# A change to a kernel

A Trainium2 kernel in Tile. Each change is traced through the code before it is run; then its result is given, and at the end why.

## The inputs

From the reference program:

~~~python
D_MODEL = 1024
BATCH = 1
SEQ = 512
DEPTH = 1
CHUNK = 64
EPS = 1e-6
POOL_WINDOWS = (2, 4, 8, 16)
POOL_WIDTH = D_MODEL
POOL_GROUP = POOL_WIDTH // len(POOL_WINDOWS)
LRU_WIDTH = D_MODEL
LRU_BLOCKS = 16
LRU_BLOCK = LRU_WIDTH // LRU_BLOCKS
CONV_WIDTH = 4
LRU_C = 8.0
SB_HEADS = 8
SB_HEAD_DIM = 128
SB_WIDTH = SB_HEADS * SB_HEAD_DIM
Q_BLOCK = 128
N_BRANCH = 3
IN_COLS = POOL_WIDTH + LRU_WIDTH + 3 * SB_WIDTH + N_BRANCH * D_MODEL
D_FF = ((8 * D_MODEL + 3 * 256 - 1) // (3 * 256)) * 256
kernel_name = "hybrid_pool_rglru_stickbreak_block"
_drawn_inputs = setup_inputs
def setup_inputs(seed: int = 0) -> dict:
    key = jax.random.key(seed)
    ks = jax.random.split(key, 24)
    f32 = jnp.float32
    nrm = lambda k, shape, s: jax.random.normal(k, shape, f32) * s
    u = jax.random.uniform(ks[13], (DEPTH, LRU_WIDTH), f32, minval=0.9, maxval=0.999)
    p = u ** (1.0 / LRU_C)
    lru_lambda = jnp.log(p) - jnp.log1p(-p)
    return {
        "x": nrm(ks[0], (BATCH, SEQ, D_MODEL), 1.0),
        "norm_mix": 1.0 + nrm(ks[1], (DEPTH, D_MODEL), 0.02),
        "w_in": nrm(ks[2], (DEPTH, D_MODEL, IN_COLS), D_MODEL ** -0.5),
        "b_gate": nrm(ks[3], (DEPTH, N_BRANCH * D_MODEL), 0.01),
        "w_pool": nrm(ks[4], (DEPTH, len(POOL_WINDOWS), POOL_GROUP, POOL_GROUP), POOL_GROUP ** -0.5),
        "pool_scale": 1.0 + nrm(ks[5], (DEPTH, POOL_WIDTH), 0.1),
        "conv_w": nrm(ks[6], (DEPTH, CONV_WIDTH, LRU_WIDTH), CONV_WIDTH ** -0.5),
        "conv_b": nrm(ks[7], (DEPTH, LRU_WIDTH), 0.01),
        "w_rg": nrm(ks[8], (DEPTH, LRU_BLOCKS, LRU_BLOCK, LRU_BLOCK), LRU_BLOCK ** -0.5),
        "b_rg": nrm(ks[9], (DEPTH, LRU_WIDTH), 0.01),
        "w_ig": nrm(ks[10], (DEPTH, LRU_BLOCKS, LRU_BLOCK, LRU_BLOCK), LRU_BLOCK ** -0.5),
        "b_ig": nrm(ks[11], (DEPTH, LRU_WIDTH), 0.01),
        "lru_lambda": lru_lambda,
        "q_norm": 1.0 + nrm(ks[14], (DEPTH, SB_HEAD_DIM), 0.02),
        "k_norm": 1.0 + nrm(ks[15], (DEPTH, SB_HEAD_DIM), 0.02),
        "w_branch": nrm(ks[16], (DEPTH, N_BRANCH, D_MODEL, D_MODEL), D_MODEL ** -0.5),
        "w_out": nrm(ks[17], (DEPTH, D_MODEL, D_MODEL), D_MODEL ** -0.5),
        "norm_ffn": 1.0 + nrm(ks[18], (DEPTH, D_MODEL), 0.02),
        "w_ffn_gate": nrm(ks[19], (DEPTH, D_MODEL, D_FF), D_MODEL ** -0.5),
        "w_ffn_up": nrm(ks[20], (DEPTH, D_MODEL, D_FF), D_MODEL ** -0.5),
        "w_ffn_down": nrm(ks[21], (DEPTH, D_FF, D_MODEL), D_FF ** -0.5),
    }
def setup_inputs(seed=0):
    import zlib
    import numpy as np
    out = dict(_drawn_inputs(seed))
    spreads = {}
    factors = {'norm_mix': 3.849,
     'b_gate': 8.0,
     'b_rg': 56.405,
     'b_ig': 48.043,
     'q_norm': 8.0,
     'k_norm': 8.0,
     'norm_ffn': 4.571,
     'conv_b': 6.204}
    for name, (base, spread) in spreads.items():
        noise = np.random.default_rng([zlib.crc32(name.encode()), seed]).standard_normal(out[name].shape)
        drawn = base * np.exp(spread * noise) if base else spread * noise
        out[name] = __import__('jax').numpy.asarray(drawn.astype(out[name].dtype))
    for name, factor in factors.items():
        out[name] = (out[name] * factor).astype(out[name].dtype)
    return out
~~~

## The kernel

This version passes the check below. Parts that the changes do not touch are left out, as marked.

~~~python
from contextlib import ExitStack, nullcontext
import concourse.bass as bass
import concourse.tile as tile
from concourse import mybir
from concourse.masks import make_identity
from concourse._compat import with_exitstack
F32 = mybir.dt.float32
F32R = mybir.dt.float32r
BF16 = mybir.dt.bfloat16
AF = mybir.ActivationFunctionType
ALU = mybir.AluOpType
AX = mybir.AxisListType
# ... lines 13 to 15 left out
D = 1024
KT = D // P
# ... lines 18 to 21 left out
HD = 128
# ... lines 23 to 30 left out
H = S // 2
# ... lines 32 to 53 left out
def layer_kernel(ctx: ExitStack, tc: tile.TileContext, x, xt, vecs, w_in, w_qkv7, w_gate7, w_pool, w_rg, w_ig,
# ... lines 55 to 103 left out
    def split_w(raw, shape, n):
# ... lines 105 to 109 left out
        with tc.high_priority(60):
            act(hi, raw, AF.Copy)
            los.append(dve.tensor_tensor(lo, raw, hi.bitcast(F32), ALU.subtract).ins)
        return hi, lo
    def add_direct(key, src, a, b):
        def make(n):
            raw = wp.tile([P, a, b], F32, tag="raw", name="raw" + n)
            raws.append(nc.sync.dma_start(raw, src).ins)
            return split_w(raw, [P, a, b], n)
        specs.append((key, make))
    def add_chunk256(key, ap, c0):
        add_direct(key + (0,), cols(ap, 0, 4, c0, 256), 4, 256)
        add_direct(key + (1,), cols(ap, 4, 4, c0, 256), 4, 256)
# ... lines 123 to 153 left out
    def add_seven(un, nm, i):
        u, pieces, shape = UNITS[un]
        last = i == pieces - 1
        def make(n):
# ... lines 158 to 166 left out
            if last:
                if un < 3:
                    seven_load(un + 1, {"S1": ("21",), "S3": ("11",), "S4": ("12",), "22": ("22",)}.get(nm, ()))
                elif un == 3 and nm == "11":
                    with tc.issue_after(add.ins):
                        seven_load(un + 1, ("21", "11"))
                elif un == 3:
                    seven_load(un + 1, {"12": ("12",), "S2": ("22",)}.get(nm, ()))
            return parts
        specs.append((("seven", u, nm, i), make))
    def add_then(f):
        specs[-1] = (specs[-1][0], lambda n, make=specs[-1][1]: (make(n), f())[0])
    for n in range(4):
        add_direct(("first", n), cols(w_in, 2 * n, 2, 5120, 512), 2, 512)
    for c in range(2, 4):
        add_gate(0, c)
    for n in (0, 1, 2, 4, 3, 5, 6, 7):
        if n < 4:
            add_lru(n)
        else:
            add_gate(1, n - 4)
    add_then(lambda: seven_load(0, ("21", "11", "12", "22")))
    for n, (u, pieces, _) in enumerate(UNITS):
        for nm in ORDER:
            for i in range(pieces):
                add_seven(n, nm, i)
    for c in POOL:
        add_pool(c)
    for br in BRANCHES[:2]:
        for c in range(4):
            add_branch(br, c)
    BORDER = ((0, "11"), (0, "S1"), (1, "S1"), (0, "S2"), (0, "12"), (0, "S3"), (1, "11"),
              (0, "S4"), (1, "S2"), (0, "22"), (1, "12"), (1, "S4"), (1, "S3"), (1, "22"))
    BY, BX = {}, {}
    BNEXT = {"11": ("21", BY), "S1": ("11", BX), "S2": ("12", BX)}
    def bsrc(u, nm):
        return w_br7[u, CH[nm], KH[nm]]
    def add_branch7(u, nm):
        def make(n):
            if nm in ("12", "22"):
                t = wp.tile([P, 2, 4, P], F32, tag="raw", name="raw" + n)
                nc.sync.dma_start(t, bsrc(u, nm))
            else:
                t = (BY if nm in ("11", "S3") else BX)[u]
            parts = split_w(t, [P, 2, 4, P], n)
            if nm in BNEXT:
                m, buf = BNEXT[nm]
                nc.gpsimd.dma_start(buf[u], bsrc(u, m), accum_op=ALU.add)
            return parts
        specs.append((("b7", u, nm), make))
    for u, nm in BORDER:
        add_branch7(u, nm)
    for c, half in ((0, 0), (1, 0), (0, 1), (1, 1), (2, 0), (2, 1), (3, 0), (3, 1)):
        add_direct(("out", c, half), cols(w_out, 4 * half, 4, c * 256, 256), 4, 256)
    for c in range(NDIRECT):
        add_chunk256(("fg", c), w_fg, c * 256)
        add_chunk256(("fu", c), w_fu, c * 256)
    n_before_down = len(specs)
    for e in range(2):
        add_direct(("fd", e), cols(w_fd, 0, 2, e * 512, 512), 2, 512)
    ready = {}
    state = {"i": 1, "stop": n_before_down, "many": True}
    def emit_next():
        i = state["i"]
        if i >= len(specs):
            return
        state["i"] = i + 1
        key, make = specs[i]
        with tc.high_priority((320 if key[:2] == ("seven", 2) else AHEAD) if i > 6 else 0):
            ready[key] = make(str(i))
    def weights(*key):
        while key not in ready:
            emit_next()
        while len(ready) < 3 and state["i"] < state["stop"]:
            emit_next()
        return ready.pop(key)
    def mm3(ps, lh, ll, rh, rl, start, stop, skip=False, b=H):
# ... lines 244 to 250 stand in the diff
            for k in range(4):
                for n, (a, b) in enumerate(((0, 0), (0, 1), (1, 0))):
                    nc.tensor.matmul(o, a_[a][:, w, k, :], il2(b_[b][:, k, :]),
                                     start=first and n == k == 0,
                                     stop=last and n == 2 and k == 3, skip_group_check=True)
    vt = cst.tile([P, NV], F32, tag="vt", name="vt")
    def vcol(name, i=0):
        o = VOFF[name] + i
        return vt[:, o:o + 1]
    warm = cst.tile([P, P], BF16, tag="warm", name="warm")
    dve.memset(warm, 1.0)
    idn = cst.tile([P, P], F32, tag="idn", name="idn")
    make_identity(nc, idn)
    ones = cst.tile([P, P], F32, tag="ones", name="ones")
    nc.gpsimd.memset(ones, 1.0)
    mhalf = cst.tile([P, 32], F32, tag="mhalf", name="mhalf")
    nc.gpsimd.memset(mhalf, -0.5)
    def rsqrt(y, ms, n, sfx, t=None, eng=dve):
        if t is None:
            t = cst.tile([P] + list(n), F32, tag="rsq" + sfx[0], name="rsq" + sfx, bufs=2)
        e = mhalf[:, 0:n[0]] if len(n) == 1 else mhalf[:, 0:8].rearrange("p (a b) -> p a b", a=2)
        nc.gpsimd.tensor_tensor(t, ms, e, ALU.pow)
        eng.tensor_tensor(y, t, t, ALU.mult)
        eng.tensor_tensor(y, y, ms, ALU.mult)
        eng.tensor_scalar(y, y, -0.5, 1.5, ALU.mult, ALU.add)
        eng.tensor_tensor(y, y, t, ALU.mult)
    merged = []
    pairs = []
    bg = []
    abg = []
    def nothing():
        pass
    def tick(n=1):
        for _ in range(n):
            if abg:
                abg.pop(0)()
            for _ in range(1 + (len(bg) > 8 and "many" in state)):
                if bg:
                    bg.pop(0)()
    def half_chunk(pss, key, half, rhs, nticks, lo_last=False):
        wh, wl = weights(*key, half)
        if lo_last:
            for lo in range(2):
                for j in range(2):
                    for k in range(4 * half, 4 * half + 4):
                        for w, r in (((wl, 0),) if lo else ((wh, 0), (wh, 1))):
                            nc.tensor.matmul(pss[j], w[:, k % 4, j * P:(j + 1) * P], il(rhs[k][r]),
                                             start=k == 0 and not lo and r == 0,
                                             stop=k == KT - 1 and bool(lo))
            return
        if key == ("br", BRANCHES[0], 0):
            for j in range(2):
                cs = slice(j * P, (j + 1) * P)
                for r in range(2):
                    for k in range(4 * half, 4 * half + 4):
                        for w in ((wh,) if r else (wh, wl)):
                            nc.tensor.matmul(pss[j], w[:, k % 4, cs], il(rhs[k][r]),
                                             start=k == r == 0 and w is wh,
                                             stop=k == KT - 1 and r == 1)
                tick(nticks)
            return
        for j in range(2):
# ... lines 313 to 320 stand in the diff
        if pool is None:
            return [pmm.tile([P, S], F32, tag="mm", name=nm + f"_{j}") for j in range(2)]
        t = pool.tile([P, 2, S], F32, tag="mm", name=nm)
        return t if pair else [t[:, j, :] for j in range(2)]
    def chan_chunk(key, rhs, nticks=0, pool=None, pair=False):
        pss = chunk_psum(key, pool, pair)
        for half in range(2):
            half_chunk(pss if type(pss) is list else [pss[:, j, :] for j in range(2)], key, half, rhs,
                       nticks)
        return pss
    def merge(br, c, pss, gts):
        for j in range(2):
            if br == BRANCHES[0]:
                if j == 0:
                    pair = mp.tile([P, 2, S], F32, tag="m", name=f"m{c}")
                    pairs.append(pair)
                m = pair[:, j, :]
                dve.scalar_tensor_tensor(two(m), two(gts[j]), 1.0, in_order(pss[j]), ALU.add, ALU.mult)
                merged.append(m)
            else:
                m = merged[2 * c + j]
                dve.scalar_tensor_tensor(two(gts[j]), two(gts[j]), 1.0, in_order(pss[j]), ALU.add, ALU.mult)
                dve.tensor_tensor(m, m, gts[j], ALU.add)
    qd = {(t, i): dr.tile([S, 512], F32, tag=f"qd{t}{i}", name=f"qd{t}{i}")
          for t in range(3) for i in range(2)}
    gd = {(br, c): dr.tile([2 * P, S], F32, tag=f"gd{br}{c}", name=f"gd{br}{c}")
          for br in range(2) for c in range(4)}
    gd2 = {(cc, j): dr.tile([P, 2, S], F32, tag=f"gd2{cc}{j}", name=f"gd2{cc}{j}")
           for cc in range(2) for j in range(2)}
    yd = [[dr.tile([P, 4, S], F32R, tag=f"yd{p_}{i}", name=f"yd{p_}{i}") for i in range(2)]
          for p_ in "hl"]
    HH = [hp.tile([P, 4, S], F32R, tag=f"HH{i}", name=f"HH{i}") for i in range(2)]
    HL = [hp.tile([P, 4, S], F32R, tag=f"HL{i}", name=f"HL{i}") for i in range(2)]
    hn = [(HH[k // 4][:, k % 4, :], HL[k // 4][:, k % 4, :]) for k in range(KT)]
    qrs = cst.tile([P, 2, 4, 8], F32, tag="qrs", name="qrs")
    qss = cst.tile([P, 4, 8], F32, tag="qss", name="qss")
    invpos = cst.tile([P, 16], F32, tag="invpos", name="invpos")
    qg = cst.tile([P, 1], F32, tag="qg", name="qg")
    cpos = cst.tile([P, 8], F32, tag="cpos", name="cpos")
    cneg = cst.tile([P, 8], F32, tag="cneg", name="cneg")
    bhalf = cst.tile([P, 16], F32, tag="bhalf", name="bhalf")
    brg = cst.tile([P, 8], F32, tag="brg", name="brg")
    with ExitStack() as first:
        ap0 = first.enter_context(tc.tile_pool(name="ap0", bufs=1))
        pools["ap0"] = ap0
        pb = first.enter_context(tc.tile_pool(name="pb", bufs=4, space=PSUM))
        def w4(shape, name, dt=F32):
            return b4(shape, name, "w", dt)
        def t4(shape, name, dt=F32):
            return b4(shape, name, "t", dt)
        wps = pb.tile([P, 2, S], F32, tag="mm", name="warm_ps")
        for i in range(WARM):
            nc.tensor.matmul(wps[:, 0, :], warm, warm.unsqueeze(1).to_broadcast([P, 4, P]), start=True, stop=True)
        xp = [w4([2, S], f"xt{n}") for n in range(4)]
        xts = [xp[k // 2][:, k % 2, :] for k in range(KT)]
        hu = []
        def load_xt(k):
            nc.sync.dma_start(xts[k], xt[k * P:(k + 1) * P, :])
        def make_h(k):
            t = t4([2, S], f"hu{k}", F32R)
            hh, hl = t[:, 0, :], t[:, 1, :]
            gcol = vcol("norm_mix", k)
            act(hh, xts[k], AF.Copy, scale=gcol)
            dve.scalar_tensor_tensor(hl, xts[k], gcol, hh.bitcast(F32), ALU.mult, ALU.subtract)
            hu.append((hh, hl))
        hi0, lo0 = (t.rearrange("p (a b) -> p a b", a=2) for t in weight_tiles("whi0", "wlo0"))
        raw0 = wp.tile([P, 2, 512], F32, tag="raw", name="raw0")
        ready["first", 0] = hi0, lo0
        src0 = cols(w_in, 0, 2, 5120, 512)
        nc.sync.dma_start(vt, vecs)
        for k in range(2):
            load_xt(k)
            (nc.sync if k else nc.scalar).dma_start(raw0[:, k, :], src0[:, k, :])
            dve.tensor_copy(hi0[:, k, :], raw0[:, k, :])
# ... lines 395 to 404 left out
        for k in range(5, KT):
# ... lines 406 to 424 left out
        def rms_broadcast():
            ps = pb.tile([P, 2, S], F32, tag="mm", name="rbps")[:, 0, :]
# ... lines 427 to 437 left out
        def norm_h(n):
            t = xp[n]
            for kk in range(2):
                k = 2 * n + kk
                dve.scalar_tensor_tensor(t[:, kk, :], xts[k], vcol("norm_mix", k), rb,
# ... lines 443 to 490 left out
        def gate_store(br, c, pss, scaled):
            gt = b4([2, S], f"gt{br}{c}")
            for j in range(2):
                o = two(gt[:, j, :])
                g = in_order(pss[j])
# ... lines 496 to 518 left out
        def lru_chunk(c):
# ... lines 520 to 533 left out
            def split():
                st["h"], st["l"] = b4([2, S], f"xch{c}", "b", F32R), b4([2, S], f"xcl{c}", "b", F32R)
                dve.tensor_copy(st["h"], xc)
                st["lo"] = dve.tensor_tensor(st["l"], xc, st["h"].bitcast(F32), ALU.subtract).ins
                st["r"], st["i"] = b4([2, S], f"lr{c}"), b4([2, S], f"li{c}")
            def gates():
                ps = [pb.tile([P, 2, S], F32, tag="mm", name=f"lg{c}{j}") for j in range(2)]
# ... lines 541 to 567 left out
        def behind_lo(c):
            return tc.issue_after(lru[c]["lo"])
        def lru_exp(cs):
            for c in cs:
# ... lines 572 to 575 left out
            for c in cs:
# ... lines 577 to 601 left out
        pss = [chunk_psum(("gate", 0, c), pb) for c in range(2)]
        for k in range(KT):
            if k % 2 == 0:
                wh, wl = weights("first", k // 2)
            for w, x_ in ((wh, 0), (wl, 0), (wh, 1)):
                for n in range(4):
                    nc.tensor.matmul(pss[n // 2][n % 2], w[:, k % 2, n * P:(n + 1) * P], il(hu[k][x_]),
                                     start=k == 0 and w is wh and x_ == 0,
                                     stop=k == KT - 1 and x_ == 1)
            if k == 3:
                input_rms()
        bg.append(rms_broadcast)
        bg.extend([lambda n=n: norm_h(n) for n in range(4)])
        bg[2:2] = [lambda: gate_store(0, 0, pss[0], False)]
        bg[4:4] = [lambda: gate_store(0, 1, pss[1], False)]
        pss.append(chan_chunk(("gate", 0, 2), hu, 2, pb))
        bg.append(lambda: gate_store(0, 2, pss[2], False))
        bg.extend([lru_constants, load_lru_weights])
        pss.append(chan_chunk(("gate", 0, 3), hu, 2, pb))
        gate_store(0, 3, pss[3], False)
        tick(len(bg))
        def gate1(c):
            gate_store(1, c, chan_chunk(("gate", 1, c), hn, 1, pb), True)
        def step(*fs):
            bg.append(lambda: [f() for f in fs])
# ... lines 627 to 646 left out
        bg.extend(prepare_t())
# ... lines 648 to 652 left out
        def post(t, i, j, r):
# ... lines 654 to 659 left out
            for a in range(2):
                for n in range(4):
                    cs = slice(n * HD, (n + 1) * HD)
                    act(z[:, a, cs], r[:, a, cs], AF.Square, accum_out=sums[:, a, n:n + 1])
            if t == 0 and i > j:
                state["last"] = lambda: turn(t, i, j, r, z)
# ... lines 666 to 670 left out
            bg.append(lambda: post2(t, i, j, r, z, sums))
# ... lines 672 to 688 left out
        def tok_product(t, nm, ps, first):
            bh, bl = BQ[WITH[nm]]
            for i in range(2):
                ah, al = weights("seven", t, nm, i)
                tick()
                for a in range(2):
                    ts_ = slice(a * P, (a + 1) * P)
                    for kk in range(2):
                        k = 2 * i + kk
                        for n, (b_, a_) in enumerate(((bh, ah), (bh, al), (bl, ah))):
                            nc.tensor.matmul(ps[:, a, :], b_[:, k, ts_], il(a_[:, kk, :]),
                                             start=first and n == k == 0, stop=n == 2 and k == 3,
                                             skip_group_check=True)
                    tick()
        for t in VKQ:
            ps = {}
            r = {}
            def snap(key, src):
                r[key] = b4([2, 512], f"r{t}{key[0]}{key[1]}")
                with tc.high_priority(EARLY):
                    state["snap"] = act(two(r[key]), in_order(src), AF.Copy, scale=-1.0 if key[0] else 1.0)
            def post_behind(key):
                with tc.issue_after(state["snap"].ins):
                    post(t, *key, r[key])
            def final(key, src):
                v = two(r[key])
                dve.tensor_tensor(v, v, in_order(src), ALU.subtract if key[0] else ALU.add)
                if (t, key) == (0, (1, 0)):
                    state["last"] = lambda v=r[key]: post(0, 1, 0, v)
                elif (t, key) != (0, (0, 0)):
                    bg.append(lambda t=t, key=key, v=r[key]: post(t, *key, v))
            def bank(nm):
                ps[nm] = pb.tile([P, 2, 512], F32, tag="mm", name=f"ps_q{t}{nm}")
                return ps[nm]
            for nm in ORDER:
# ... lines 724 to 744 left out
                if (t, nm) == (VKQ[0], "S3"):
                    def last_scan():
                        for j in range(2):
                            with tc.issue_after(los[j - 5]):
# ... lines 749 to 758 left out
        for cc in range(2):
            tx, ty = (b4([2, S], f"g{n}{cc}", "bw"[cc]) for n in "xy")
            if cc:
                dve.memset(pb.tile([P, 2, S], F32, tag="mm", name="skip_g")[:, 0, 0:1], 0.0)
            Y = pb.tile([P, 2, S], F32, tag="mm", name=f"ps_gy{cc}")
            X = pb.tile([P, 2, S], F32, tag="mm", name=f"ps_gx{cc}")
# ... lines 765 to 772 left out
            for nm in ORDER:
# ... lines 774 to 782 left out
                if (cc, nm) == (0, "S4"):
                    state["last"]()
                if (cc, nm) == (1, "S1"):
                    with tc.issue_after(los[-1]):
                        state["last"]()
                if (cc, nm) == (1, "12"):
                    q_scales()
        while bg:
# ... lines 791 to 806 left out
    with ExitStack() as mix:
# ... lines 808 to 852 left out
        def pool_back(g, j):
            wh, wl = pool_w[g]
            hl = pool_p[g]
            ps = paux.tile([P, S], F32, tag="aux", name=f"pps{g}{j}")
            for kk in range(2):
                cs = slice(j * P, (j + 1) * P)
                mm3(ps, wh[:, kk, cs], wl[:, kk, cs], hl[kk][0], hl[kk][1], kk == 0, kk == 1)
# ... lines 860 to 865 left out
        def queue_pool_back(g):
            for j in range(2):
                bg.append(lambda j=j: pool_back(g, j))
            if g == POOL[1]:
                bg.append(lambda: load_pool_weights(1))
        def pool_chunk(g):
            pss = chan_chunk(("pool", g), hn, 1)
            us = [evac_u(pss[j], f"up{g}{j}", g == POOL[3]) for j in range(2)]
# ... lines 874 to 878 left out
            bg.extend([lambda: mean(0), lambda: mean(1)])
            if g != POOL[0]:
                queue_pool_back(POOL[POOL.index(g) - 1])
                back = bg[-3 if POOL.index(g) == 2 else -2]
                bg[bg.index(back)] = lambda: (back(), split.pop(0)())
            else:
                bg.append(lambda: split.pop(0)())
# ... lines 886 to 890 left out
        def branch(br, c, rhs):
            with tc.issue_after(raws[-1]) if (br, c) == (1, 2) else nullcontext():
# ... lines 893 to 897 left out
        def head_tasks(h):
# ... lines 899 to 939 left out
            def scores(a):
# ... lines 941 to 943 left out
                for i in ZORDER[a]:
# ... lines 945 to 949 left out
                    mm3(z[:, c0:c0 + n], qh[:, ii], ql[:, ii], kh[:, 0:n], kl[:, 0:n], True, True, b=64)
# ... lines 951 to 954 left out
                for i in ZORDER[a]:
                    _, c0, n = ZSEG[i]
                    cs = slice(c0, c0 + n)
                    zs, Ki, Ai = z[:, cs], K[:, cs], A[:, cs]
# ... lines 959 to 968 left out
            def wtrans():
# ... lines 970 to 984 left out
                state["wtl", h] = lo.ins
            def yout():
                ps = paux.tile([P, S], F32, tag="aux", name=f"py{h}")
                vh, vl = st["v"]
                for k in range(3):
                    t, c0, q0 = WTSEG[k]
                    ws = slice(c0, c0 + (4 - q0) * P)
                    mm3(ps[:, q0 * P:], vh[:, k, :], vl[:, k, :], wth[t][:, ws], wtl[t][:, ws],
# ... lines 993 to 1022 left out
        def third_part(n):
            y, b = ysb[n + 4], ysb[n][:, H:S]
            hl = [slot_ld(f"B34{p_}{n}", (2, H), F32R) for p_ in "hl"]
            with tc.issue_after(state["wtl", min(n + 5, 7)]):
# ... lines 1027 to 1073 left out
        tick(max(len(bg), len(abg)))
        del state["many"]
    pmms.close()
    fp = ctx.enter_context(tc.tile_pool(name="fp", bufs=4, space=PSUM, reuse_waits="tile"))
    for n in range(2):
        nc.vector.memset(fp.tile([P, 2, S], F32, tag="mm", name=f"skip{n}")[:, 0, 0:1], 0.0)
    mt = [None] * KT
    with ExitStack() as third:
        ap2 = third.enter_context(tc.tile_pool(name="ap2", bufs=4, reuse_waits="tile"))
        bg.extend([lambda n=n: third_part(n) for n in range(4)] + [lambda n=n: fourth_part(n) for n in range(4)])
# ... lines 1084 to 1116 left out
        for u, nm in BORDER:
            z, half, first_, sn, ts_ = plan[nm]
            if (u, z) not in bank:
                bank[u, z] = fp.tile([P, 2, S], F32, tag="mm", name=f"ps_b{z}{u}")
# ... lines 1121 to 1123 left out
            for w in range(2):
                o = ps[:, w, half * H:(half + 1) * H]
                for k in range(4):
                    for n, (x_, y_) in enumerate(((0, 0), (0, 1), (1, 0))):
                        nc.tensor.matmul(o, ah[x_][:, w, k, :], il2(b[k][y_]), start=first_ and n == k == 0,
                                         stop=n == 2 and k == 3, skip_group_check=True)
            if sn is not None:
                if (u, sn) not in snaps:
                    snaps[u, sn] = ap2.tile([P, 2, S], F32, tag="t", name=f"bt{u}{sn}")
                with tc.high_priority(EARLY):
                    act(two2(snaps[u, sn][:, :, ts_]), in_order2(ps[:, :, hi]), AF.Copy,
                        scale=-1.0 if sn and (u, sn) in gated else 1.0)
            if nm in ("S2", "S3") and (u, sn) in gated:
                gate7(u, sn)
            tick()
            if nm == "S4":
                merge7(u, 0, ps)
            if nm == "22":
                merge7(u, 1, ps)
    late.close()
    with ExitStack() as ffn:
        gp = ffn.enter_context(tc.tile_pool(name="gp", bufs=GBUFS))
        def g4(shape, name, dt=F32):
            return gp.tile([P] + shape, dt, tag="g", name=name)
        def small(name, bufs=1, tag=None, dt=F32):
            return gp.tile([P, S], dt, tag=tag or name, name=name, bufs=bufs)
        onesr = cst.tile([P, P], F32R, tag="onesr", name="onesr")
        act(onesr, ones, AF.Copy)
        sqsum = small("sqsum")
        rb2 = small("rb2")
        x1p = {}
        x1 = []
        h2 = []
        for c in range(4):
            xr = g4([2, S], f"xr{c}")
            nc.sync.dma_start(xr, xt[2 * c * P:(2 * c + 2) * P, :].rearrange("(j p) t -> p j t", p=P))
            if c == 0:
                psh = [chunk_psum(("out", n), fp) for n in range(2)]
                for half in range(2):
                    for n in range(2):
                        half_chunk(psh[n], ("out", n), half, mt, 0, n == half == 0)
            pss = psh[c] if c < 2 else chan_chunk(("out", c), mt, pool=fp)
            hh = g4([2, S], f"h2h{c}", F32R)
            hl = g4([2, S], f"h2l{c}", F32R)
            for j in range(2):
                k = 2 * c + j
                if c % 2 == 0:
                    x1p[c // 2, j] = mp.tile([P, 2, S], F32, tag="m", name=f"x1{c}{j}")
                t = x1p[c // 2, j][:, c % 2, :]
                dve.tensor_tensor(two(t), in_order(pss[j]), two(xr[:, j, :]), ALU.add)
                x1.append(t)
                gcol = vcol("norm_ffn", k)
                act(hh[:, j, :], t, AF.Copy, scale=gcol)
                dve.scalar_tensor_tensor(hl[:, j, :], t, gcol, hh[:, j, :].bitcast(F32), ALU.mult,
                                         ALU.subtract)
                h2.append((hh[:, j, :], hl[:, j, :]))
                if k == 0:
                    act(sqsum, t, AF.Square)
                else:
                    sq = small(f"sq2{k}", 2, "sq2")
                    act(sq, t, AF.Square)
                    dve.tensor_tensor(sqsum, sqsum, sq, ALU.add)
        def rms2():
            sh = small("sqh", 2, "sq2", F32R)
            sl = small("sql", 2, "sq2", F32R)
            act(sh, sqsum, AF.Copy)
            dve.tensor_tensor(sl, sqsum, sh.bitcast(F32), ALU.subtract)
            ps = fp.tile([P, 2, S], F32, tag="mm", name="ps_rms2")[:, 0, :]
            nc.tensor.matmul(ps, onesr, sh, start=True, stop=False)
            nc.tensor.matmul(ps, onesr, sl, start=False, stop=True)
            ms = small("ms2", 2, "sq2")
            t = small("rst2", 2, "sq2")
            dve.tensor_scalar(ms, ps, 1.0 / D, EPS, ALU.mult, ALU.add)
            tc.keep_in_program_order(nc.scalar.preload_act_table_set("natural_log_exp_and_others"))
            act(t, ms, AF.Ln)
            act(t, t, AF.Exp, scale=-0.5)
            dve.tensor_tensor(rb2, t, t, ALU.mult)
# ... lines 1201 to 1206 stand in the diff
            for j in range(2):
                b = BN.setdefault((k // 4, j), None)
                if b is None:
                    b = BN[k // 4, j] = corner([4, H], f"hn{k // 4}{j}")
                js = slice(j * H, (j + 1) * H)
                dve.scalar_tensor_tensor(b[:, k % 4, :], x1[k][:, js], vcol("norm_ffn", k),
                                         rb2[:, js], ALU.mult, ALU.mult)
        def split_b(nm, key, which=0):
            h, l = g4([4, H], f"B{which}{nm}h", F32R), g4([4, H], f"B{which}{nm}l", F32R)
            act(h, BN[key], AF.Copy)
            dve.tensor_tensor(l, BN[key], h.bitcast(F32), ALU.subtract)
            B[which, nm] = h, l
        def diff_b(nm, x, y, sign=1.0):
            BN[nm] = corner([4, H], f"hn{nm}")
            if sign > 0:
                dve.tensor_tensor(BN[nm], BN[x], BN[y], ALU.subtract)
            else:
                dve.scalar_tensor_tensor(BN[nm], BN[x], sign, BN[y], ALU.mult, ALU.subtract)
        def prepare_b():
            nrm = [lambda k=k: norm2(k) for k in range(8)]
            return nrm[:4] + [lambda: split_b("11", (0, 0))] + nrm[4:] + [
                lambda: split_b("21", (1, 0)),
                lambda: diff_b("T1", (0, 0), (0, 1)),
                lambda: diff_b("T2", "T1", (1, 1), -1.0),
                lambda: split_b("T2", "T2"),
                lambda: split_b("T1", "T1"),
                lambda: diff_b("T3", (1, 1), (0, 1)),
                lambda: split_b("T3", "T3"),
                lambda: split_b("22", (1, 1)),
                lambda: diff_b("T4", "T2", (1, 0), -1.0),
                lambda: split_b("T4", "T4")]
        FROM = {"S1": "21", "S3": "11", "S4": "S2"}
        SUMS = {"S2": (("S3", "11", "21", ALU.add), ("S2", "S3", "22", ALU.add)),
                "S1": (("S1", "21", "22", ALU.add),),
                "S4": (("S4", "12", "S2", ALU.add),)}
        DOWN = NF // 2
        NU = DOWN - NDIRECT - NTOK
        steps = [(u, nm, i) for u in range(NU) for nm in ORDER for i in range(2 if u < NTOK else 1)]
        raw = {}
        A = {}
        made = [0, 0]
        def usrc(u, nm, i):
            return w_fgu7[u, CH[nm], KH[nm], i]
        def load_a(u):
            if u >= NTOK:
                for nm in ("11", "21", "22", "12"):
                    raw[u, nm, 0] = t = corner([2, 4, P], f"w{u}_{nm}")
                    nc.sync.dma_start(t, w_fgl7[u - NTOK, CH[nm], KH[nm]])
                return
            for nm, base, more in (("21", "21", "22"), ("S3", "11", "21") if u == 0 else ("11", "11", None)):
                for i in range(2):
                    raw[u, nm, i] = t = corner([2, 512], f"w{u}_{nm}{i}")
                    nc.sync.dma_start(t, usrc(u, base, i))
                    if more:
                        nc.gpsimd.dma_start(t, usrc(u, more, i), accum_op=ALU.add)
                if (u, nm) == (0, "21"):
                    load_raw(u, "11")
                    load_raw(u, "12")
        def load_raw(u, nm):
            for i in range(2):
                raw[u, nm, i] = t = (corner([2, 512], f"w{u}_{nm}{i}") if (u, nm, i) == (0, "12", 1) else
                                     wp.tile([P, 2, 512], F32, tag="raw", name=f"w{u}_{nm}{i}"))
                state["raw"] = nc.sync.dma_start(t, usrc(u, nm, i)).ins
        def make_s2(u, i):
            raw[u, "S2", i] = t = g4([2, 512], f"w{u}_S2{i}")
            dve.tensor_tensor(t, raw[u, "21", i], raw[u, "11", i], ALU.add)
        def make_a(upto):
            while made[0] < min(upto, len(steps)):
                u, nm, i = steps[made[0]]
                made[0] += 1
                while made[1] < min(u + (1 if (u, nm) in ((0, "11"), (0, "12"), (0, "S2"), (0, "S1")) else 2), NU):
                    with tc.issue_after(state["raw"]) if made[1] == 1 else nullcontext():
                        load_a(made[1])
                    made[1] += 1
# ... lines 1281 to 1291 left out
                if (u, nm, i) == (0, "12", 0):
                    with tc.issue_after(state["lo"]):
# ... lines 1294 to 1302 left out
        def split_a(src, n, shape=(2, 4, P)):
            if len(shape) == 2:
                h, l = (t.rearrange("p (k c) -> p k c", k=shape[0]) for t in weight_tiles("wh" + n, "wl" + n))
            else:
                h, l = (t.rearrange("p (w k c) -> p w k c", w=2, k=4)
                        for t in weight_tiles("wh" + n, "wl" + n))
            act(h, src, AF.Copy)
            state["lo"] = dve.tensor_tensor(l, src, h.bitcast(F32), ALU.subtract).ins
# ... lines 1311 to 1333 left out
        def seven(c):
            a = g4([2, S], f"act{c}")
            tx, ty = g4([2, S], f"tx{c}"), g4([2, S], f"ty{c}")
            Y = fp.tile([P, 2, S], F32, tag="mm", name=f"ps_y{c}")
            X = fp.tile([P, 2, S], F32, tag="mm", name=f"ps_x{c}")
# ... lines 1339 to 1348 left out
            for n, (nm, ps, half, first, t, ts_, src, ss) in enumerate(plan):
                make_a(n0 + n + 3)
                product(A.pop((u, nm, 0)), B[0, WITH[nm]], ps, half, first, True)
                if t is not None:
                    last = act(two2(t[:, :, ts_]), in_order2(src[:, :, ss]), AF.Copy).ins
# ... lines 1354 to 1361 left out
                if toload and nm in LOADS.get(u - NTOK, ()):
                    with tc.issue_after(last):
                        load_act()
            acts[c] = a
        ad = [dr.tile([4, S // 32, 4096], F32, tag=f"ad{u}", name=f"ad{u}") for u in range(NTOK)]
        toload = []
        tail = []
        LOADS = {0: ("S4",), 1: ("S2",)}
        def load_act():
            c = toload.pop(0)
            u, m = divmod(c - NDIRECT, 2)
            acts[c] = t = g4([2, S], f"act{c}")
            for w in range(2):
                nc.sync.dma_start(t[:, w].rearrange("p (b i) -> p b i", i=32),
                                  ad[u][2 * m + w].rearrange("b (p i) -> p b i", i=32))
        def seven_tok(u):
            v = {}
            def bank(n):
                return fp.tile([P, 2, 512], F32, tag="mm", name=f"ps_{n}{u}")
            def snap(key, ps):
                v[key] = g4([2, 512], f"v{u}{key[0]}{key[1]}")
                return act(two(v[key]), in_order(ps), AF.Copy).ins
            def add(key, ps):
                dve.tensor_tensor(two(v[key]), two(v[key]), in_order(ps), ALU.add)
            def done(j):
                g, t = v["g", j], v["u", j]
                act(g, g, AF.Silu)
                dve.scalar_tensor_tensor(t, t, -1.0, g, ALU.mult, ALU.mult)
                dve.transpose(g.rearrange("p a c -> p (a c)"), t.rearrange("p a c -> p (a c)"))
                for h in range(2):
                    n = 4 * (2 * j + h)
                    nc.gpsimd.dma_start(ad[u][:, n:n + 4].rearrange("m b (j i) -> (b j) m i", i=P),
                                        g[:, h].rearrange("p (m i) -> p m i", i=P))
            def finish(j):
                if u < NTOK - 1:
                    done(j)
                else:
                    tail.append(lambda: done(j))
            ps = {}
            n0 = steps.index((u, "11", 0))
            for n, nm in enumerate(ORDER):
                dst = {"S2": "11", "S3": "11", "S4": "S1"}.get(nm, nm)
                if dst == nm:
                    ps[nm] = bank({"11": "yh", "12": "xl", "S1": "xh", "22": "yl"}[nm])
                bh, bl = B[0, WITH[nm]]
                for i in range(2):
                    make_a(n0 + 2 * n + i + 3)
                    ah, al = A.pop((u, nm, i))
                    for a in range(2):
                        ts_ = slice(a * P, (a + 1) * P)
                        for kk in range(2):
                            k = 2 * i + kk
                            for m, (b_, a_) in enumerate(((bh, ah), (bh, al), (bl, ah))):
                                nc.tensor.matmul(ps[dst][:, a, :], b_[:, k, ts_], il(a_[:, kk, :]),
                                                 start=dst == nm and m == k == 0, stop=m == 2 and k == 3,
                                                 skip_group_check=True)
                if nm == "11":
                    snap(("g", 0), ps["11"])
                elif nm == "12":
                    add(("g", 0), ps["12"])
                elif nm == "S2":
                    last = snap(("g", 1), ps["11"])
                elif nm == "S1":
                    snap(("u", 1), ps["S1"])
                elif nm == "S3":
                    last = snap(("u", 0), ps["11"])
                    add(("u", 1), ps["11"])
                elif nm == "S4":
                    add(("g", 1), ps["S1"])
                    finish(1)
                else:
                    add(("u", 0), ps["22"])
                    finish(0)
                if toload and nm in ("S2", "S3"):
                    with tc.issue_after(last):
                        load_act()
# ... lines 1438 to 1444 stand in the diff
            if c == NDIRECT - 1:
                make_a(3)
            a = g4([2, S], f"act{c}")
            def direct_act(j, c=c, a=a, pg=pg, pu=pu):
                sg = small(f"sg{c}{j}", 2, "sq2")
                dve.tensor_tensor(two(sg), in_order(pg[j]), two(rb2), ALU.mult)
                act(sg, sg, AF.Silu)
                dve.tensor_tensor(two(sg), two(sg), in_order(pu[j]), ALU.mult)
                dve.tensor_tensor(a[:, j, :], sg, rb2, ALU.mult)
            if c < NDIRECT - 1:
                direct_act(0), direct_act(1)
            acts[c] = a
        tick(len(bg))
        after = {(0, 1): lambda: direct_act(0), (0, 2): lambda: direct_act(1)}
        for u in range(NTOK):
            seven_tok(u)
        for c in range(NDIRECT + 2 * NTOK, DOWN):
            if c == DOWN - 1:
                ah, al = g4([2, S], "ah", F32R), g4([2, S], "al", F32R)
                act(ah, acts[0], AF.Copy)
                dve.tensor_tensor(al, acts[0], ah.bitcast(F32), ALU.subtract)
            seven(c)
        state["stop"] = len(specs)
        pds = []
        for m in range(4):
            t = fp.tile([P, 2, S], F32, tag="mm", name=f"ps_d{m}")
            pds += [t[:, 0, :], t[:, 1, :]]
        DORDER = ("11", "12", "S1", "S2", "S3", "S4", "22")
        SETS = ((0, 0), (0, 1), (None, 2), (1, 0), (1, 1))
        USE = (((0, 0, 0, 4), (1, 1, 0, 4), (2, 2, 0, 2)), ((2, 2, 2, 2), (3, 0, 0, 4), (4, 1, 0, 4)))
        dsets = [(nm, n) for nm in DORDER for n in range(5)]
        DX, DY, DR, DA = {}, {}, {}, {}
        def dsrc(nm, n):
            return w_fd7[CH[nm], KH[nm], n]
        def dload(nm, n, buf):
            buf[n] = t = (g4 if n == 2 else lambda sh, name: corner(sh, name))([2, 4, P], f"dw{nm}{n}")
            nc.sync.dma_start(t, dsrc(nm, n))
        def dadd(nm, n, buf):
            return nc.gpsimd.dma_start(buf[n], dsrc(nm, n), accum_op=ALU.add).ins
        NEXT = {"11": ("21", DY), "S1": ("11", DX), "S2": ("12", DX)}
        dmade = [0, 0]
        def dfetch(upto):
            while dmade[1] < min(upto, len(dsets)):
                nm, n = dsets[dmade[1]]
                dmade[1] += 1
                if nm in ("12", "22"):
                    DR[nm, n] = t = wp.tile([P, 2, 4, P], F32, tag="raw", name=f"dr{nm}{n}")
                    nc.sync.dma_start(t, dsrc(nm, n))
        def make_d(upto):
            while dmade[0] < min(upto, len(dsets)):
                nm, n = dsets[dmade[0]]
                dmade[0] += 1
                dfetch(dmade[0])
                if nm in ("12", "22"):
                    t = DR.pop((nm, n))
                else:
                    t = (DY if nm in ("11", "S3") else DX)[n]
                DA[nm, n] = split_a(t, f"d{nm}{n}")
                if nm in NEXT:
                    m, buf = NEXT[nm]
                    last = dadd(m, n, buf)
                    if (nm, n) == ("11", 4):
                        dload("21", 2, DX)
                        with tc.issue_after(last):
                            dadd("22", 2, DX)
                dfetch(dmade[0] + 2)
        def in_place(dst, sign, op, other):
            return [lambda kh=kh: [tc.keep_in_program_order(
                dve.scalar_tensor_tensor(t, t, sign, o, ALU.mult, op)) for t, o in zip(ablk(dst[0], kh, dst[1]), ablk(other[0], kh, other[1]))]
                    for kh in range(3)]
        def both(nm, i, j):
            return [lambda kh=kh: split_d2(nm, kh, i, j) for kh in range(3)]
        bg.extend([lambda: [dload("11", n, DY) for n in range(5)],
                   lambda: [dload("21", n, DX) for n in (0, 1, 3, 4)],
# ... lines 1519 to 1524 left out
        for e in range(2):
            wh, wl = weights("fd", e)
            if e == 0:
                for n in range(3):
                    bg.pop(0)()
            make_d(e + 1)
            for j in range(4):
                m = 4 * e + j
                cs = slice(j * P, (j + 1) * P)
                for kk in range(2):
                    mm3(pds[m], wh[:, kk, cs], wl[:, kk, cs], ah[:, kk, :], al[:, kk, :], kk == 0, kk == 1)
# ... lines 1536 to 1540 left out
        tick(len(bg))
# ... lines 1542 to 1545 left out
        XY = {(q, z): fp.tile([P, 2, S], F32, tag="mm", name=f"ps_d{z}{q}")
# ... lines 1547 to 1557 left out
        def piece(nm, q, use, ps, half, first, last, ws=(0, 1)):
            n, kh, k0, nk = use
            a_, b_ = DA[nm, n], DB[nm, kh]
            for w in ws:
                o = ps[:, w, half * H:(half + 1) * H]
                for k in range(nk):
                    for i, (a, b) in enumerate(((0, 0), (0, 1), (1, 0))):
                        nc.tensor.matmul(o, a_[a][:, w, k0 + k, :], il2(b_[b][:, k, :]),
                                         start=first and i == k == 0,
                                         stop=last and i == 2 and k == nk - 1, skip_group_check=True)
# ... lines 1568 to 1641 left out
~~~

## The check

Each version is built for the chip and then run in the instruction-level simulator with its race detector on. The run must end, and the outputs must be finite and agree with the reference within bounds. A version can fail by a data race, a semaphore race, a deadlock, NaN or inf, wrong values, a read of memory that it has not written, or a refusal by the build. The simulator fills memory that was never written with NaN and refuses most reads of bytes that still belong to an earlier tile. Tile gives a tile its slot at its first write; tiles of one tag take their slots in the order in which the code first writes them, while other ready work may be reordered; a deadlock over slots is found when the kernel is built.

## Change 1, to the kernel above

~~~diff
--- before.py
+++ after.py
@@ -244,7 +244,7 @@
         rh, rl = il(rh, b), il(rl, b)
         nc.tensor.matmul(ps, lh, rh, start=start, stop=False, skip_group_check=skip)
         nc.tensor.matmul(ps, lh, rl, start=False, stop=False, skip_group_check=skip)
-        nc.tensor.matmul(ps, ll, rh, start=False, stop=stop, skip_group_check=skip)
+        return nc.tensor.matmul(ps, ll, rh, start=False, stop=stop, skip_group_check=skip)
     def product(a_, b_, ps, half, first, last, ws=(0, 1)):
         for w in ws:
             o = ps[:, w, half * H:(half + 1) * H]
@@ -313,8 +313,11 @@
             for kk in range(4):
                 k = 4 * half + kk
                 cs = slice(j * P, (j + 1) * P)
-                mm3(pss[j], wh[:, kk, cs], wl[:, kk, cs], rhs[k][0], rhs[k][1],
-                    k == 0, k == KT - 1)
+                mm = mm3(pss[j], wh[:, kk, cs], wl[:, kk, cs], rhs[k][0], rhs[k][1],
+                         k == 0, k == KT - 1)
+                if (key, k, j) == (("fg", 0), 6, 0):
+                    with tc.issue_after(mm.ins):
+                        state["mid"]()
             tick(nticks)
     def chunk_psum(key, pool, pair=False):
         nm = "ps_" + "_".join(map(str, key))
@@ -1201,6 +1204,10 @@
             dve.tensor_tensor(rb2, rb2, ms, ALU.mult)
             dve.tensor_scalar(rb2, rb2, -0.5, 1.5, ALU.mult, ALU.add)
             dve.tensor_tensor(rb2, rb2, t, ALU.mult)
+        def mid():
+            rms2()
+            bg.extend(prepare_b())
+        state["mid"] = mid
         BN = {}
         B = {}
         def norm2(k):
@@ -1438,7 +1445,6 @@
                 if (u, n) in after:
                     after[u, n]()
             toload.extend(range(NDIRECT + 2 * u, NDIRECT + 2 * u + 2))
-        bg.extend([lambda: None, rms2] + prepare_b())
         for c in range(NDIRECT):
             pg = chan_chunk(("fg", c), h2, 3, fp)
             pu = chan_chunk(("fu", c), h2, 3, fp)
~~~

### Trace

**1. The hunks in order.**
- Hunk 1: `mm3` now returns its third matmul. Operands and flags are unchanged.
- Hunk 2: the general loop of `half_chunk` keeps that return value. At `(key, k, j) == (("fg", 0), 6, 0)` it calls `state["mid"]()` under `tc.issue_after(mm.ins)`.
- Hunk 3: defines `mid`, which runs `rms2()` and then `bg.extend(prepare_b())`, and stores it in `state`. It touches `sq2` tiles, one `fp` tile of tag `mm`, `rb2`, and later the `g` and corner tiles.
- Hunk 4: removes `bg.extend([lambda: None, rms2] + prepare_b())` before the `NDIRECT` loop.

**2. Does the trigger fire, and exactly once?** `chan_chunk(("fg", c), h2, 3, fp)` passes `key=("fg", 0)` to `half_chunk` for halves 0 and 1. `lo_last` is False and the key is not the first branch's, so the changed loop runs. With `k = 4 * half + kk`, k is 0 to 3 in half 0 and 4 to 7 in half 1. k = 6 occurs once for j = 0, at half 1 with kk = 2. The j = 1 pass and key `("fu", 0)` fail the comparison. One call results, before `fu` 0 begins.

**3. Are the names bound?** `state["mid"] = mid` runs while the ffn block is set up, after `rms2` is defined. `prepare_b`, `norm2`, `split_b` and `diff_b` are bound later in that block, all above the `NDIRECT` loop, and are looked up only when called. `BN = {}` and `B = {}` come right after `mid` and before any call. The `"out"` chunks run earlier but never match the key. `.ins` is taken from instruction results elsewhere (`dve.tensor_tensor(...).ins`, `act(...).ins`), and `mm` is the result of an instruction call of the same kind.

**4. Are `rms2`'s inputs written?** It reads `sqsum`, written by `act(sqsum, t, AF.Square)` at k = 0 and added to through k = 7 in the `out` loop, which precedes the `fg` loop. `onesr` is written by `act(onesr, ones, AF.Copy)`. `sh`, `sl`, `ms` and `t` are each written before they are read. The four `sq2` tiles over two slots are first written in the same order as before, and each predecessor's last reader comes earlier in the code.

**5. Does the open group in `pss[0]` suffer from matmuls placed between k = 6 and k = 7?** With S = 512 in fp32, each `[:, j, :]` is 2048 bytes, one bank. `pg` is a two-bank tile of `fp`. `ps_rms2` is another `fp` tile, so its `start=True` falls in another bank. The Trainium skill's PSUM page says a first matmul clears written-bits only in its own bank and quadrants, so the partial sum of `pss[0]` survives. The replaced placement also ran with `pss[0]` open: the first `tick(3)`, after half 0 and j = 0, popped the empty lambda, `rms2` and `norm2(0)`. k = 7 then adds with `start=False` and stops.

**6. Are there enough PSUM slots, in an order without a cycle?** `fp` has 4 buffers of two banks, all 8 banks. First writes go: `out` 0, 1, 2, 3, `fg` 0, `ps_rms2`, `fu` 0. That order equals the earlier one, only with `ps_rms2` later in time. `ps_rms2` needs the slot of an `out` tile drained by `dve.tensor_tensor(two(t), in_order(pss[j]), ...)`, and those adds do not wait for the `fg` chunk. `fg` 0, `ps_rms2` and `fu` 0 can be held together, three of the 4 buffers.

**7. Can `issue_after` make a cycle?** It adds edges only for instructions on the tensor engine, here the two matmuls with `onesr`, which go behind `mm`. `mm` depends on `wh`, `wl`, `h2` and the `fg` tile, none of which needs `rb2` or `prepare_b`. `mm` therefore never waits for `rms2`. The ACT and DVE instructions get no edge.

**8. Who reads `rb2` or `B` too early?** `rb2` is read by `norm2` and `direct_act`. `norm2` now comes only from the list extended after `rms2()`. `direct_act` is called after `pu`, or from `after`, so after the `fg` 0 chunk. Tile orders these by their data.

**9. How does the background list drain?** `prepare_b` has 4 + 1 + 4 + 10 = 19 entries. `state["many"]` was deleted, so `tick(3)` pops three.
- Before: 21 entries; 12 left in `fg` 0 and 9 in `fu` 0, so none remained.
- Now, provided that nothing else is queued: the two ticks of half 1 in `fg` 0 pop 6, `norm2(0..3)`, `split_b("11")`, `norm2(4)`.
- `fu` 0 pops 12, ending with `diff_b("T4")`. One remains: `split_b("T4", "T4")`.

If `NDIRECT` is above 1, the next chunk's first tick runs it. If it is 1, it runs at `tick(len(bg))` after `make_a(3)`. The value of `NDIRECT` is on a line left out.

**10. Does the late entry break a reader of `B[0, "T4"]`?** `tick(len(bg))` precedes `for u in range(NTOK): seven_tok(u)`, the first consumer shown through `B[0, WITH[nm]]`. The key exists by then and the bytes are written first. Internal order also holds: `norm2(0..7)` precede every `split_b` and `diff_b` that uses their `BN` keys, since the list order is unchanged.

**11. Can the late `split_b("T4")` deadlock over slots when `NDIRECT` is 1?** `BN["T4"]` keeps one corner tile while `make_a(3)` traces the loads of unit 0, which take at most five corner tiles (`21` twice, `S3` twice, `12` once). `diff_b("T4")` was already traced, so the corner order is the old one. The other seven `BN` tiles have their last readers in entries traced before `make_a(3)`, so they can be freed without `split_b("T4")`. Seven can serve five loads.

In tag `g`, `act0` is created before `B0T4h` and `B0T4l`, but a slot goes at the first write. In that case `act0` is first written in `direct_act` from `after`, behind the tick. If lines 1281 to 1302 write `S2` tiles in the first three steps, those go ahead of `B0T4h`. They read raw tiles `21` and `11`, which by the previous paragraph need not wait for `BN["T4"]`. The h2 tiles in the same tag are freed by `fg` and `fu` matmuls already traced. No edge back to `split_b("T4")` appears. `GBUFS`, `corner` and those make_a lines are left out, so this rests on the printed lines.

**12. Does the removed block leave anything waiting?** It had no explicit wait or semaphore, and its empty lambda only spaced the tick. Queue order changes for `norm2` against weight splits move time, and Tile derives the semaphores from the data.

**13. Weighing.** The riskiest new access is the `ps_rms2` matmul pair inside the open `fg` 0 group. It closes by `ps = fp.tile([P, 2, S], F32, tag="mm", name="ps_rms2")[:, 0, :]`, a separate bank. The remaining doubt is slot order around `split_b("T4")` after `make_a(3)`, where no cycle was found. All arithmetic is unchanged and each read follows its write, so the forecast is a pass.

Verdict before the run: it passes the check (chance of passing: 83 in 100).

### Result

The version passed the check.

## Why change 1 passed

A near version read memory that it had not written, or went out of bounds:

~~~text
RuntimeError: Attempt to read data for sbuf tensor rb2_5160 (id: 752) accessed memory that's potentially conflicting with
  - g031_4520 (line 801, id: 680)
~~~

From that version to this one:

~~~diff
--- before.py
+++ after.py
@@ -1205,5 +1205,8 @@
             dve.tensor_scalar(rb2, rb2, -0.5, 1.5, ALU.mult, ALU.add)
             dve.tensor_tensor(rb2, rb2, t, ALU.mult)
-        state["mid"] = rms2
+        def mid():
+            rms2()
+            bg.extend(prepare_b())
+        state["mid"] = mid
         BN = {}
         B = {}
@@ -1443,5 +1446,4 @@
                     after[u, n]()
             toload.extend(range(NDIRECT + 2 * u, NDIRECT + 2 * u + 2))
-        bg.extend([lambda: None, lambda: None] + prepare_b())
         for c in range(NDIRECT):
             pg = chan_chunk(("fg", c), h2, 3, fp)
~~~

The change could most easily have broken at the order of `rb2`'s write and its readers. `tick` pops queued work at trace time, and Tile can only order a read behind a write already traced.

`mid` calls `rms2()` before `bg.extend(prepare_b())`. No `norm2` can therefore be in `bg` until every line writing `rb2` has been traced. The first pop comes at the `tick(nticks)` after half 1, j = 0.

The near version set `state["mid"] = rms2` but still ran `bg.extend([lambda: None, lambda: None] + prepare_b())` before the loop. `many` is deleted, so `tick(3)` pops three. After half 0, j = 0 of `fg` 0 it took both empty lambdas and `norm2(0)`. The tick after j = 1 took `norm2(1)` to `norm2(3)`. `rms2` was traced only later, at half 1, k = 6.

The message reports a read of `rb2` in bytes conflicting with `g031`, an earlier tile. The reader is likely `norm2(0)`, though no instruction is named. The deciding order, the reader traced before the writer, comes from the code's queue. The refusal of such a read is the simulator's.

On a chip. No chip run of this version is shown, and a pass in the simulator leaves that open.

The trace in hindsight. The forecast was right. Steps 8 and 9 decided it: `norm2` "now comes only from the list extended after `rms2()`", and the pops then run in order.

The recount agrees: 19 entries, 6 popped in `fg` 0, 12 in `fu` 0, one left. 

Step 13 ranked the PSUM group as the riskiest access, while the near version failed at the `rb2` order that step 8 had closed.

Step 11 rests on left-out lines: `ORDER`, `corner`, `GBUFS`, `NDIRECT` and part of `make_a`. Its limit to unit 0's loads depends on the second name in `ORDER`. The pass shows that no slot deadlock was found when this version was built.

To carry over. When a producer moves from a background queue to a fixed call point, count the pops from the first tick and check that no queued reader is traced before that call. Queuing the readers from the producer's own call, as `mid` does, fixes that order.
